# A change to a kernel

A Trainium2 kernel in Tile. Each change is traced through the code before it is run; then its result is given, and at the end why.

## The inputs

From the reference program:

~~~python
D_MODEL = 1024
BATCH = 1
SEQ = 1024
DEPTH = 2
N_A = max(1, DEPTH // 2)
N_B = DEPTH - N_A
HGRN_HEADS = 8
HGRN_DK = D_MODEL // HGRN_HEADS
HGRN_DV = D_MODEL // HGRN_HEADS
HGRN_FDIM = HGRN_HEADS * HGRN_DK
HGRN_CHUNK = 16
SB_HEADS = 8
SB_HEAD_DIM = 128
SB_DIM = SB_HEADS * SB_HEAD_DIM
SB_QBLOCK = 128
PEER_HEADS = 4
PEER_NKEYS = 128
PEER_N = PEER_NKEYS * PEER_NKEYS
PEER_DK = 256
PEER_TOPK = 16
PEER_TOKEN_BLOCK = 128
NORM_EPS = 1e-6
kernel_name = 'hgrn2_stickbreak_peer_yoco'
_drawn_inputs = setup_inputs
def setup_inputs(seed: int = 0) -> dict:
    key = jax.random.key(seed)
    ks = jax.random.split(key, 22)
    D = D_MODEL
    def nrm(k, shape, std):
        return jax.random.normal(k, shape, jnp.float32) * std
    return {
        'x': nrm(ks[0], (BATCH, SEQ, D), 1.0),
        'c': nrm(ks[1], (BATCH, D), 1.0),
        'ada_w': nrm(ks[2], (DEPTH, D, 6 * D), 0.5 * D ** -0.5),
        'ada_b': nrm(ks[3], (DEPTH, 6 * D), 0.02),
        'norm_mix_g': 1.0 + nrm(ks[4], (DEPTH, D), 0.02),
        'norm_ffn_g': 1.0 + nrm(ks[5], (DEPTH, D), 0.02),
        'hgrn_w_in': nrm(ks[6], (N_A, D, 2 * HGRN_FDIM + 2 * D), D ** -0.5),
        'hgrn_lb_logits': nrm(ks[7], (N_A + 1, HGRN_FDIM), 0.5),
        'hgrn_onorm_g': 1.0 + nrm(ks[8], (N_A, D), 0.02),
        'hgrn_w_out': nrm(ks[9], (N_A, D, D), D ** -0.5),
        'kv_ada_w': nrm(ks[10], (D, 2 * D), 0.5 * D ** -0.5),
        'kv_ada_b': nrm(ks[11], (2 * D,), 0.02),
        'kv_norm_g': 1.0 + nrm(ks[12], (D,), 0.02),
        'kv_w': nrm(ks[13], (D, 2 * SB_DIM), D ** -0.5),
        'sb_w_q': nrm(ks[14], (N_B, D, SB_DIM), D ** -0.5),
        'sb_w_out': nrm(ks[15], (N_B, SB_DIM, D), SB_DIM ** -0.5),
        'peer_w_q': nrm(ks[16], (DEPTH, D, PEER_HEADS * PEER_DK), D ** -0.5),
        'peer_subkeys': nrm(ks[17], (DEPTH, PEER_HEADS, 2, PEER_NKEYS, PEER_DK // 2), (PEER_DK // 2) ** -0.5),
        'peer_u': nrm(ks[18], (DEPTH, PEER_N, D), D ** -0.5),
        'peer_v': nrm(ks[19], (DEPTH, PEER_N, D), PEER_HEADS ** -0.5),
        'final_norm_g': 1.0 + nrm(ks[20], (D,), 0.02),
    }
def setup_inputs(seed=0):
    import zlib
    import numpy as np
    out = dict(_drawn_inputs(seed))
    spreads = {}
    factors = {'norm_mix_g': 6.387,
     'norm_ffn_g': 37.152,
     'hgrn_lb_logits': 3.934,
     'hgrn_onorm_g': 8.0,
     'kv_ada_b': 6.29,
     'kv_norm_g': 28.028,
     'final_norm_g': 8.099}
    for name, (base, spread) in spreads.items():
        noise = np.random.default_rng([zlib.crc32(name.encode()), seed]).standard_normal(out[name].shape)
        drawn = base * np.exp(spread * noise) if base else spread * noise
        out[name] = __import__('jax').numpy.asarray(drawn.astype(out[name].dtype))
    for name, factor in factors.items():
        out[name] = (out[name] * factor).astype(out[name].dtype)
    return out
~~~

## The kernel

This version passes the check below. Parts that the changes do not touch are left out, as marked.

~~~python
# ... lines 1 to 5 stand in the diff
from concourse import mybir
from concourse.masks import make_identity
from concourse._compat import with_exitstack
F32 = mybir.dt.float32
I32 = mybir.dt.int32
U32 = mybir.dt.uint32
AF = mybir.ActivationFunctionType
ALU = mybir.AluOpType
PSUM = bass.MemoryType.PSUM
DRAM = bass.MemoryType.DRAM
EPS = 1e-6
# ... lines 17 to 24 stand in the diff
@with_exitstack
def tile_model(ctx, tc, x, cin, small, ada, w_in, w_out, kvada, kvw, sbq, sbo, wq, subk, tab0, tab1, out):
    nc = tc.nc
    V, S, G, T = nc.vector, nc.scalar, nc.gpsimd, nc.tensor
    cp = ctx.enter_context(tc.tile_pool(name="cp", bufs=1))
    sp = ctx.enter_context(tc.tile_pool(name="sp", bufs=1))
# ... lines 31 to 37 stand in the diff
        seq[0] += 1
# ... lines 39 to 46 stand in the diff
    def at(t):
        tc.cur_priority = int(20 * t) + 10
    def sm(tag, shape, dt=F32, bufs=2):
        seq[0] += 1
        return sp.tile(list(shape), dt, tag=tag, name=f"{tag}_{seq[0]}", bufs=bufs)
    def bank(tag="ps"):
# ... lines 53 to 60 stand in the diff
        return t
    crow, trow = unit("wt", (128, 1024))[0:1, :], unit("wt", (128, 1024))[0:1, :]
    nc.sync.dma_start(out=crow, in_=cin)
    sml = cp.tile([128, small.shape[1]], F32, name="sml")
    nc.sync.dma_start(out=sml, in_=small)
    adab = sml[:, 8:104]
    nmg, nfg = sml[:, 104:120], sml[:, 120:136]
    kvg, kvb = sml[:, 136:144], sml[:, 144:160]
    fin = sml[:, 184:192]
    ong, lbl = sml[:, 160:168], sml[:, 168:184]
    ident = cp.tile([128, 128], F32, name="ident")
    make_identity(nc, ident)
    anti = cp.tile([128, 128], F32, name="anti")
    G.memset(anti, 0.0)
    G.affine_select(out=anti, in_=anti, compare_op=ALU.not_equal, fill=1.0, base=-127, pattern=[[1, 128]], channel_multiplier=1)
    ones = cp.tile([128, 128], F32, name="ones")
    G.memset(ones, 1.0)
    nhalf = cp.tile([128, GH, 8], F32, name="nhalf")
    G.memset(nhalf, -0.5)
    iota16 = cp.tile([128, 16], F32, name="iota16")
    G.iota(iota16, pattern=[[1, 16]], base=0, channel_multiplier=0, allow_small_or_imprecise_dtypes=True)
    amask = cp.tile([128, 128], F32, name="amask")
    G.memset(amask, 0.0)
    G.affine_select(out=amask, in_=amask, compare_op=ALU.is_gt, fill=BIG, base=-127, pattern=[[1, 128]], channel_multiplier=1)
    start = cp.tile([128, GH * 8, 16], F32, name="start")
# ... lines 86 to 90 left out
        G.affine_select(out=rq[:, :, j, :], in_=rq[:, :, j, :], compare_op=ALU.not_equal, fill=1.0, base=0, pattern=[[-32, 4], [-1, 32]], channel_multiplier=1)
    qmask = cp.tile([128, 4], F32, name="qmask")
    delta = cp.tile([128, 32], F32, name="delta")
    G.memset(delta, 0.0)
    for j in range(4):
        G.affine_select(out=delta, in_=delta, compare_op=ALU.not_equal, fill=1.0, base=-32 * j, pattern=[[-1, 32]], channel_multiplier=1)
    V.tensor_reduce(out=qmask, in_=rq[:, :, 0, :], axis=mybir.AxisListType.X, op=ALU.add)
    def zero_where(t, pattern, base, cm, op):
        G.affine_select(out=t, in_=t, compare_op=op, fill=0.0, base=base, pattern=pattern, channel_multiplier=cm)
    mk = []
    for lvl in range(3):
        m = sm("qr", [128, 128 * GMAX], bufs=1)[:, 0:128]
# ... lines 103 to 112 left out
            n = 128 // (2 * B)
            zero_where(z, [[-2 * B, n], [0, B]], 0, 1, ALU.is_ge)
            zero_where(z, [[2 * B, n], [0, B]], B - 1, -1, ALU.is_ge)
        mi = cp.tile([128, 128], I32, name=f"mk{lvl}")
        V.tensor_copy(mi, m)
        mk.append(mi)
    NSC = 2
    scTs = []
    for i in range(NSC):
        t = cp.tile([128, 128], F32, name=f"scT{i}")
# ... lines 123 to 128 stand in the diff
    for half in range(2):
        c = slice(512 * half, 512 * half + 512)
        ps = bank()
        T.matmul(ps, lhsT=ones[0:1, :], rhs=crow[:, c], start=True, stop=True)
        S.activation(act_c[:, c], ps, AF.Copy, scale=0.5)
    lb = cp.tile([128, 8], F32, name="lb")
    fb = cp.tile([128, 8], F32, name="fb")
    fa = cp.tile([128, 8], F32, name="fa")
    onh = cp.tile([128, 8], F32, name="onh")
    V.tensor_sub(lb, lbl[:, 0:8], lbl[:, 8:16])
    S.activation(lb, lb, AF.Sigmoid)
    V.tensor_scalar(out=fb, in0=lb, scalar1=-0.5, scalar2=0.5, op0=ALU.mult, op1=ALU.add)
    V.tensor_scalar(out=fa, in0=lb, scalar1=0.5, scalar2=0.5, op0=ALU.mult, op1=ALU.add)
    V.tensor_scalar_mul(onh, ong, 0.5)
# ... lines 143 to 148 stand in the diff
            w = unit(w, (128, 1024)) if isinstance(w, str) else w
            load(w, src_ap[g])
            V.scalar_tensor_tensor(w, w, 1.0, act_c, op0=ALU.mult, op1=ALU.mult, accum_out=acc[:, g:g + 1])
        V.tensor_add(dst[:, 0:n], acc[:, 0:n], bias)
    LATE = ["gv", "gv", "gu"]
    def mod(l, m, tags):
# ... lines 155 to 165 stand in the diff
        fold_gain(modc[l][:, 8:16], nmg[:, 8 * l:8 * l + 8])
    def mods_ffn(l):
        mod(l, 2, LATE)
        mod(l, 3, LATE)
        mod(l, 4, LATE)
        fold_gain(modc[l][:, 32:40], nfg[:, 8 * l:8 * l + 8])
    def mods_out(l):
        mod(l, 5, LATE)
    def rstd_of(src, scratch, tag):
        n = len(scratch)
        ss = sm(f"ss_{tag}", [128, 2])
        for i, t in enumerate(scratch):
            S.activation(t, src[:, 1024 // n * i:1024 // n * (i + 1)], AF.Square, accum_out=ss[:, i:i + 1])
        r = sm(f"rstd_{tag}", [128, 1])
        if n == 2:
            G.tensor_tensor(out=ss[:, 0:1], in0=ss[:, 0:1], in1=ss[:, 1:2], op=ALU.add)
        G.tensor_scalar(out=r, in0=ss[:, 0:1], scalar1=1.0 / 1024, scalar2=EPS, op0=ALU.mult, op1=ALU.add)
        G.tensor_tensor(out=r, in0=r, in1=nhalf[:, 0, 0:1], op=ALU.pow)
        return r
    def normed(h, dst):
        r = rstd_of(h, [dst], "mix")
        S.activation(dst, h, AF.Copy, scale=r)
        return dst
    def normed_blocks(blocks):
        return [normed(hts[b], t) for b, t in zip(blocks, parts(ktile()))]
    def norm_T(hs, dst, scale, shift, rev=False):
        for half in range(2):
            ps = bank()
            for j in range(4):
                k = 4 * half + j
                T.matmul(ps[:, 128 * j:128 * j + 128], lhsT=hs[:, 128 * k:128 * k + 128], rhs=anti if rev else ident, start=True, stop=True)
            for j in range(4):
# ... lines 198 to 210 stand in the diff
            S.copy(gsb, row_bcast(modc[l][:, 16:24], half, "ps"))
            ws = [wload(w_ap[4 * half + c]) for c in range(4)]
            for i, b in enumerate(blocks):
                at(t0 + (t1 - t0) * (half * n + i) / (2 * n))
                ps = bank()
                for c in range(4):
                    for k in range(8):
                        T.matmul(ps[:, blk(c)], lhsT=oT[:, k, blk(i)], rhs=ws[c][:, k, :], start=(k == 0), stop=(k == 7))
# ... lines 219 to 242 stand in the diff
            at(t0 + 0.67 * d * hd / 8)
            hgrn_head(n, hd, hT, oT, r8)
# ... lines 245 to 252 stand in the diff
        G.tensor_tensor(out=r, in0=r, in1=nhalf[:, 0:n, 0:4], op=ALU.pow)
        for i in range(n):
            ps = bank()
# ... lines 256 to 262 stand in the diff
        q1, q2, q3, q0, k0, P, kd, k1, vv, k2, k3 = (kt[:, i, 0:W] for i in range(11))
        thq, thf, thg = q1, q2, q3
        fg, kk, kT = k0, k1, P
        gt = oT[:, hd, 0:W]
        sq = k2
        for m in range(4):
            w = wload(w_in[hd, m])
            ps = bank("pj")
            pw = ps[:, 0:W]
            if m != 2:
                for k in range(8):
                    T.matmul(pw, lhsT=w[:, k, :], rhs=hT[:, k, 0:W], start=(k == 0), stop=(k == 7))
            else:
                for i in range(n):
                    for k in range(8):
                        T.matmul(ps[:, blk(i)], lhsT=hT[:, k, blk(i)], rhs=w[:, k, :], start=(k == 0), stop=(k == 7))
            if m == 0:
                S.activation(thf, pw, AF.Tanh, scale=0.5)
                S.activation(fg, thf, AF.Identity, scale=fb[:, hd:hd + 1], bias=fa[:, hd:hd + 1])
                V.tensor_scalar_max(fg, fg, lb[:, hd:hd + 1])
                S.activation(kk, fg, AF.Copy, scale=-0.5, bias=0.5)
                V.tensor_tensor_scan(out=P, data0=start[:, 0:8 * n].rearrange("p c j -> p (c j)"), data1=fg, initial=1.0, op0=ALU.max, op1=ALU.mult)
                V.reciprocal(out=kd, in_=P)
                V.tensor_tensor(out=kd, in0=kd, in1=kk, op=ALU.mult)
            elif m == 1:
                S.activation(thq, pw, AF.Tanh, scale=0.5)
# ... lines 289 to 295 left out
        F = sm("F", [128, 6, GH * 8], bufs=1)
# ... lines 297 to 300 left out
        G.tensor_tensor(out=L32[:, 0:4 * n], in0=Le, in1=Lo, op=ALU.mult)
        G.tensor_tensor(out=L64[:, 0:2 * n], in0=a32[:, :, 0], in1=a32[:, :, 1], op=ALU.mult)
        G.tensor_tensor(out=L128[:, 0:n], in0=a64[:, :, 0], in1=a64[:, :, 1], op=ALU.mult)
# ... lines 304 to 327 left out
        for i in range(n):
            T.transpose(pk[:, blk(i)], k3[:, blk(i)], ident)
        S.copy(kT, pk[:, 0:W])
        hp = bank("po")
        po, pss = hp[:, 0:384], hp[:, 384:384 + GH]
        for i in range(n):
            c = blk(i)
            c0 = slice(128 * i, 128 * i + 64)
            c1 = slice(128 * i + 64, 128 * i + 128)
            ps = bank()
            T.matmul(ps[:, 0:128], lhsT=kd[:, c], rhs=q0[:, c], start=True, stop=True)
            T.matmul(ps[:, 128:256], lhsT=k0[:, c], rhs=q0[:, c], start=True, stop=True)
            T.matmul(ps[:, 256:384], lhsT=k1[:, c], rhs=q1[:, c], start=True, stop=True)
            T.matmul(ps[0:64, 384:448], lhsT=k2[:, c0], rhs=q2[:, c1], start=True, stop=True)
            sT = scTs[sc_i[0] % NSC]
            sc_i[0] += 1
            for lvl in range(3):
                V.copy_predicated(sT, mk[lvl], ps[:, 128 * lvl:128 * lvl + 128])
            S.copy(sT[0:64, 64:128], ps[0:64, 384:448])
            T.matmul(po[:, c], lhsT=vv[:, c], rhs=sT, start=True, stop=False)
            T.matmul(po[:, c], lhsT=state[:, hd, :], rhs=q3[:, c], start=False, stop=True)
            pst = bank()[:, 0:128]
            T.matmul(pst, lhsT=kT[:, c], rhs=vv[:, c], start=True, stop=True)
            V.scalar_tensor_tensor(state[:, hd, :], state[:, hd, :], L128[:, i:i + 1], pst, op0=ALU.mult, op1=ALU.add)
        S.activation(sq, po[:, 0:W], AF.Square)
        V.scalar_tensor_tensor(oT[:, hd, 0:W], po[:, 0:W], onh[:, hd:hd + 1], gt, op0=ALU.mult, op1=ALU.mult)
# ... lines 354 to 374 stand in the diff
            ps = bank("pj")
            for k in range(8):
                T.matmul(ps[:, 0:128 * n], lhsT=w[:, k, :], rhs=hT[:, k, 0:128 * n], start=(k == 0), stop=(k == 7))
            qr = sm("qr", [128, 128 * GMAX], bufs=1)
            S.copy(qr[:, 0:128 * n], ps[:, 0:128 * n])
            ps = bank()
            for i in range(n):
                T.matmul(ps[:, blk(i)], lhsT=qr[:, blk(i)], rhs=skt[l][:, j, :], start=True, stop=True)
            for i in range(n):
# ... lines 384 to 397 stand in the diff
        V.match_replace(out=work, in_to_replace=val[:, 0:8], in_values=src, imm_value=NEG)
        V.max(out=val[:, 8:16], in_=work)
        V.max_index(out=idx[:, 8:16], in_max=val[:, 8:16], in_values=work)
    def pick(eg, h, s, ix):
        cand = sm("cand", [128, 16, 16], bufs=1)
        V.tensor_tensor(out=cand, in0=s[:, 0, :, None].to_broadcast([128, 16, 16]), in1=s[:, 1, None, :].to_broadcast([128, 16, 16]), op=ALU.add)
        src = cand.rearrange("p a b -> p (a b)")
        flat = sm("flat", [128, 16], U32)
        top16(eg[:, 1, 16 * h:16 * h + 16], flat, src, src)
        ixf, hlf = sm("ixf", [128, 2, 16]), sm("hlf", [128, 2, 16])
        V.tensor_copy(ixf, ix)
        hl = sm("hl", [128, 2, 16], U32)
        V.tensor_scalar(out=hl[:, 0], in0=flat, scalar1=4, op0=ALU.logical_shift_right, scalar2=None)
        V.tensor_scalar(out=hl[:, 1], in0=flat, scalar1=15, op0=ALU.bitwise_and, scalar2=None)
        V.tensor_copy(hlf, hl)
        oh = sm("oh", [128, 2, 16, 16], bufs=1)
        V.tensor_tensor(out=oh, in0=hlf[:, :, :, None].to_broadcast([128, 2, 16, 16]), in1=iota16[:, None, None, :].to_broadcast([128, 2, 16, 16]), op=ALU.is_equal)
# ... lines 415 to 423 stand in the diff
        V.tensor_tensor(out=best, in0=best, in1=mx[:, :, None].to_broadcast([128, 4, 16]), op=ALU.subtract)
        S.activation(best, best, AF.Exp)
        sm4 = sm("sm4", [128, 4])
        V.tensor_reduce(out=sm4, in_=best, axis=mybir.AxisListType.X, op=ALU.add)
        V.reciprocal(out=sm4, in_=sm4)
        V.tensor_tensor(out=best, in0=best, in1=sm4[:, :, None].to_broadcast([128, 4, 16]), op=ALU.mult)
# ... lines 430 to 519 stand in the diff
            ps = bank("pj")
# ... lines 521 to 527 stand in the diff
            at(t0 + d * (0.12 + 0.58 * hd / 8))
            kt = ktile()
            kh, vh, th, st = parts(kt)
            kh, vh = (t.rearrange("p (a t) -> p a t", a=8) for t in (kh, vh))
            for j, t, spill in ((hd, kh, kD), (8 + hd, vh, vD)):
                w = wload(kvw[j])
                if blocks[0] > 0:
                    nc.sync.dma_start(out=t[:, old, :], in_=spill[hd, :, old, :])
                ps = bank("pj")
                if j < 8:
                    for k in range(8):
                        T.matmul(ps[:, 0:W], lhsT=w[:, k, :], rhs=hT[:, k, 0:W], start=(k == 0), stop=(k == 7))
                else:
                    for i in range(n):
                        for k in range(8):
                            T.matmul(ps[:, blk(i)], lhsT=hT[:, k, blk(i)], rhs=w[:, k, :], start=(k == 0), stop=(k == 7))
                S.copy(t[:, r0:r0 + n, :], ps[:, 0:W].rearrange("p (i t) -> p i t", i=n))
                if blocks[-1] < 7:
                    nc.sync.dma_start(out=spill[hd, :, r0:r0 + n, :], in_=t[:, r0:r0 + n, :])
            for i, b in enumerate(blocks):
                attn_head(b, qT[:, hd, blk(i)], kh, vh, th, st)
        mix_out(qT, blocks, sbo, 1, t0 + 0.7 * d, t0 + 0.8 * d)
        route_group(1, blocks, t0 + 0.8 * d, t1)
    def attn_head(b, qT, kh, vh, th, st):
        n = b + 1
        L = 128 * n
        for h0 in range(0, n, 4):
            m = min(4, n - h0)
            ps = bank("pj")
            i0 = 7 - b + h0
            o = ps[:, 0:128 * m]
            T.matmul(o, lhsT=qT, rhs=kh[:, i0:i0 + m, :].rearrange("p a t -> p (a t)"), start=True, stop=(h0 > 0))
            if h0 == 0:
                T.matmul(ps[:, 0:128], lhsT=ident, rhs=amask, start=False, stop=True)
            S.activation(th[:, 128 * h0:128 * (h0 + m)], o, AF.Tanh, scale=0.5 / math.sqrt(128.0))
        V.memset(st[:, 0:1], 1.0)
        V.tensor_scalar(out=st[:, 1:L], in0=th[:, 0:L - 1], scalar1=-0.5, scalar2=0.5, op0=ALU.mult, op1=ALU.add)
        V.tensor_tensor_scan(out=st[:, 1:L], data0=st[:, 1:L], data1=ones[:, 0:1].to_broadcast([128, L - 1]), initial=1.0, op0=ALU.mult, op1=ALU.mult)
        V.scalar_tensor_tensor(th[:, :L], th[:, :L], 1.0, st[:, :L], op0=ALU.add, op1=ALU.mult)
        po = bank("po")
        for h0 in range(0, n, 4):
            m = min(4, n - h0)
            ps = bank()
            for j in range(m):
                T.transpose(ps[:, blk(j)], th[:, blk(h0 + j)], ident)
            S.copy(st[:, 128 * h0:128 * (h0 + m)], ps[:, 0:128 * m])
        for j in range(n):
            T.matmul(po[:, 0:128], lhsT=vh[:, 7 - b + j, :], rhs=st[:, blk(j)], start=(j == 0), stop=(j == n - 1))
        S.activation(qT, po[:, 0:128], AF.Copy, scale=0.5)
    def late_mods():
        mods_out(0)
# ... lines 579 to 593 stand in the diff
    mods_ffn(0)
    at(60)
# ... lines 596 to 616 stand in the diff
def chunked_cols(w):
    k, n = w.shape
    return w.T.reshape(n // 128, 128, 1024)
def cols(v):
    return v.reshape(-1, 128).T
def layout(x, c, ada_w, ada_b, norm_mix_g, norm_ffn_g, hgrn_w_in, hgrn_lb_logits, hgrn_onorm_g, hgrn_w_out,
           kv_ada_w, kv_ada_b, kv_norm_g, kv_w, sb_w_q, sb_w_out, peer_w_q, peer_subkeys, peer_u, peer_v, final_norm_g):
    small = np.concatenate([cols(c), cols(ada_b), cols(norm_mix_g), cols(norm_ffn_g), cols(kv_norm_g), cols(kv_ada_b),
                            cols(hgrn_onorm_g), cols(hgrn_lb_logits), cols(final_norm_g)], axis=1)
    win = chunked(hgrn_w_in[0]).reshape(4, 8, 128, 1024)[[1, 0, 2, 3]].transpose(1, 0, 2, 3)
    return [
# ... lines 628 to 631 left out
        (peer_u[0], peer_v[0]), (peer_u[1], peer_v[1]),
    ]
_NAMES = ["x", "c", "small", "ada", "w_in", "w_out", "kvada", "kvw", "sbq", "sbo", "wq", "subk", "tab0", "tab1"]
def build(nc, arrs):
    import concourse.tile as _tile
    feed, args = {}, []
    def put(name, a):
        a = np.ascontiguousarray(a)
        feed[f"in_{name}_dram"] = a
        return nc.dram_tensor(f"in_{name}_dram", a.shape, mybir.dt.from_np(a.dtype), kind="ExternalInput").ap()
    for name, a in zip(_NAMES, arrs):
# ... lines 643 to 646 left out
    args.append(nc.dram_tensor("out_0_dram", (1024, 1024), F32, kind="ExternalOutput").ap())
# ... lines 648 to 658 left out
~~~

## The check

Each version is built for the chip and then run in the instruction-level simulator with its race detector on. The run must end, and the outputs must be finite and agree with the reference within bounds. A version can fail by a data race, a semaphore race, a deadlock, NaN or inf, wrong values, a read of memory that it has not written, or a refusal by the build. The simulator fills memory that was never written with NaN and refuses most reads of bytes that still belong to an earlier tile. Tile gives a tile its slot at its first write; tiles of one tag take their slots in the order in which the code first writes them, while other ready work may be reordered; a deadlock over slots is found when the kernel is built.

## Change 1, to the kernel above

~~~diff
--- before.py
+++ after.py
@@ -1,5 +1,5 @@
 import math
-from contextlib import ExitStack
+from contextlib import ExitStack, nullcontext
 import numpy as np
 import concourse.bass as bass
 import concourse.tile as tile
@@ -17,8 +17,13 @@
 G0 = [[0, 1], [2, 3, 4], [5, 6, 7]]
 G1 = [[0, 1, 2, 3], [4, 5, 6, 7]]
 GH, GMAX = 3, 4
+TAIL = 2
+LEAD, LEAD_FROM = 3, 99
+ULEAD, RLEAD = 100, 60
+W4, SEL, RB = 4, 2, 2
 BIG = -1e30
 NEG = -3.0e38
+_stage = [lambda label: None]
 T0, PERIOD = 300.0, 205.0
 W0 = [(5, 280), (260, T0 + 2 * PERIOD - 40), (T0 + 1.6 * PERIOD, T0 + 5 * PERIOD - 100)]
 W1 = [(T0 + 4.1 * PERIOD, T0 + 7.8 * PERIOD), (T0 + 8.1 * PERIOD, T0 + 11.8 * PERIOD)]
@@ -31,7 +36,7 @@
     bp = ctx.enter_context(tc.tile_pool(name="bp", bufs=1))
     pp = ctx.enter_context(tc.tile_pool(name="pp", bufs=1, space=PSUM))
     dp = ctx.enter_context(tc.tile_pool(name="dp", bufs=1, space=DRAM))
-    BUFS = dict(wt=4, h=8, T=2, K=2, gu=4, gv=5, hn2=2, bc=2, bg=1, gs=1)
+    BUFS = dict(wt=4, h=8, T=2, K=2, gu=4, gv=5, hn2=2, bc=2, bg=1, gs=1, st=1)
     PBUFS = dict(ps=2, pj=2, po=1, pq=1)
     seq = [0]
     def unit(tag, shape=(128, 1024)):
@@ -39,8 +44,10 @@
         return bp.tile(list(shape), F32, tag=tag, name=f"{tag}_{seq[0]}", bufs=BUFS[tag])
     def ktile():
         return unit("K", (128, 11, 128 * GH))
-    def group_tile():
-        return unit("T", (128, 8, 128 * GMAX))
+    def group_tile(n=GMAX):
+        t = unit("T", (128, 1024 * GMAX))
+        spare = [t[:, 1024 * i:1024 * i + 1024] for i in range(n, GMAX)]
+        return t[:, 0:1024 * n].rearrange("p (k t) -> p k t", k=8), spare
     def parts(t):
         f = t.rearrange("p a w -> p (a w)")
         return [f[:, 1024 * i:1024 * i + 1024] for i in range(4)]
@@ -53,8 +60,16 @@
         seq[0] += 1
         return pp.tile([128, 512], F32, tag=tag, name=f"{tag}_{seq[0]}", bufs=PBUFS[tag])
     last = {}
+    def after(key):
+        return tc.issue_after(last[key]) if key in last else nullcontext()
     def load(dst, ap):
         last["load"] = nc.sync.dma_start(out=dst, in_=ap).ins
+    def hold(ap, places):
+        if not places:
+            return wload(ap)
+        t = places.pop(0)
+        load(t, ap)
+        return t.rearrange("p (k n) -> p k n", k=8)
     def wload(ap, tag="wt", shape=(128, 8, 128)):
         t = unit(tag, shape)
         load(t if len(shape) == 2 else t.rearrange("p k n -> p (k n)"), ap)
@@ -123,6 +138,11 @@
         G.memset(t, 0.0)
         scTs.append(t)
     hts = [unit("h") for _ in range(8)]
+    def row_bcast(col, half, tag):
+        ps = bank(tag)
+        for k in range(4):
+            T.matmul(ps[:, 128 * k:128 * k + 128], lhsT=col[:, 4 * half + k:4 * half + k + 1].to_broadcast([128, 128]), rhs=ident, start=True, stop=True)
+        return ps
     S.activation(trow, crow, AF.Tanh, scale=0.5)
     V.scalar_tensor_tensor(crow, trow, 1.0, crow, op0=ALU.add, op1=ALU.mult)
     act_c = unit("hn2")
@@ -143,6 +163,7 @@
     modc = [cp.tile([128, 48], F32, name=f"modc{l}") for l in range(2)]
     modk = cp.tile([128, 16], F32, name="modk")
     def mod_cols(dst, src_ap, n, bias, tags):
+        _stage[0]('mod')
         acc = sm("macc", [128, 16])
         for g in range(n):
             w = tags[g % len(tags)]
@@ -155,11 +176,6 @@
         mod_cols(modc[l][:, 8 * m:8 * m + 8], ada[l, 8 * m:8 * m + 8], 8, adab[:, 48 * l + 8 * m:48 * l + 8 * m + 8], tags)
     def fold_gain(scale, gain):
         V.scalar_tensor_tensor(scale, scale, 1.0, gain, op0=ALU.add, op1=ALU.mult)
-    def row_bcast(col, half, tag):
-        ps = bank(tag)
-        for k in range(4):
-            T.matmul(ps[:, 128 * k:128 * k + 128], lhsT=col[:, 4 * half + k:4 * half + k + 1].to_broadcast([128, 128]), rhs=ident, start=True, stop=True)
-        return ps
     def mods_mix(l, tags):
         mod(l, 0, tags[:8])
         mod(l, 1, tags[-8:])
@@ -198,13 +214,14 @@
                 k = 4 * half + j
                 src = ps[:, 128 * j:128 * j + 128]
                 if j % 2:
-                    S.activation(dst[:, k, :], src, AF.Identity, scale=scale[:, k:k + 1], bias=shift[:, k:k + 1])
+                    last["norm"] = S.activation(dst[:, k, :], src, AF.Identity, scale=scale[:, k:k + 1], bias=shift[:, k:k + 1]).ins
                 else:
                     V.tensor_scalar(out=dst[:, k, :], in0=src, scalar1=scale[:, k:k + 1], scalar2=shift[:, k:k + 1], op0=ALU.mult, op1=ALU.add)
     def blk(i):
         return slice(128 * i, 128 * i + 128)
     def mix_out(oT, blocks, w_ap, l, t0, t1):
         n = len(blocks)
+        _stage[0](f"M{l}{blocks}")
         for half in range(2):
             at(t0 + (t1 - t0) * half / 2)
             gsb = unit("gs", (128, 512))
@@ -219,24 +236,27 @@
                 V.tensor_tensor(out=ps, in0=gsb, in1=ps, op=ALU.mult)
                 hh = hts[b][:, 512 * half:512 * half + 512]
                 V.tensor_tensor(out=hh, in0=hh, in1=ps, op=ALU.add)
-    state = cp.tile([128, 8, 128], F32, name="state")
+    state = unit("st", (128, 8, 128))
     G.memset(state, 0.0)
     R = {}
     sc_i = [0]
     def hgrn_group(blocks, t0, t1):
         at(t0)
         d = t1 - t0
+        _stage[0](f"H{blocks}")
         n = len(blocks)
-        hT = group_tile()
+        hT, _ = group_tile(n)
         for b in blocks:
             if b in G0[0]:
                 load(hts[b], x[blk(b), :])
             else:
                 with tc.issue_after(last["w_in"]):
                     load(hts[b], x[blk(b), :])
-        for i, hs in enumerate(normed_blocks(blocks)):
+        with after("norm0"):
+            hss = normed_blocks(blocks)
+        for i, hs in enumerate(hss):
             norm_T(hs, hT[:, :, blk(i)], modc[0][:, 8:16], modc[0][:, 0:8])
-        oT = group_tile()
+        oT, spare = group_tile(n)
         last["w_in"] = last["load"]
         r8 = sm("r8", [128, GH, 8])
         for hd in range(8):
@@ -245,8 +265,89 @@
             if hd % 4 == 3:
                 norm_heads(n, hd // 4, oT, r8)
         last["w_in"] = last["load"]
-        mix_out(oT, blocks, w_out, 0, t0 + 0.67 * d, t0 + 0.8 * d)
-        route_group(0, blocks, t0 + 0.8 * d, t1)
+        mix_route(oT, blocks, spare, t0 + 0.67 * d, t1)
+    def mix_route(oT, blocks, spare, t0, t1):
+        _stage[0](f"M0{blocks}")
+        n = len(blocks)
+        d = t1 - t0
+        when = [t0 + d * (0.2 + 0.8 * i / n) for i in range(n)]
+        at(t0)
+        if 0 not in skt:
+            skt[0] = bp.tile([128, 8, 128], F32, tag="skt", name="skt0", bufs=1)
+            nc.sync.dma_start(out=skt[0], in_=subk[0])
+        hT, spare2 = group_tile(n)
+        held = spare + spare2 + parts(ktile())
+        early_ws = []
+        if blocks == G0[0]:
+            work = [hts[7 - i] for i in range(n)]
+            early_ws = hts[2:6]
+        else:
+            p = parts(ktile())
+            work = p[:n]
+            held += hts[blocks[-1] + 1:] + p[n:]
+            early_ws = held[8:]
+        ws = []
+        def part_mix(half, i):
+            b = blocks[i]
+            ps = bank()
+            for c in range(4):
+                for k in range(8):
+                    T.matmul(ps[:, blk(c)], lhsT=oT[:, k, blk(i)], rhs=ws[c][:, k, :], start=(k == 0), stop=(k == 7))
+            V.tensor_tensor(out=ps, in0=gsb[half], in1=ps, op=ALU.mult)
+            hh = hts[b][:, 512 * half:512 * half + 512]
+            V.tensor_tensor(out=hh, in0=hh, in1=ps, op=ALU.add)
+        gsb = []
+        early = 1 if len(held) >= 8 else n
+        for half in range(2):
+            at(t0)
+            g = unit("gs", (128, 512))
+            S.copy(g, row_bcast(modc[0][:, 16:24], half, "ps"))
+            gsb.append(g)
+            ws[:] = [hold(w_out[4 * half + c], early_ws if half else []) for c in range(4)]
+            if half == 0:
+                for i in range(n):
+                    part_mix(0, i)
+        for i in range(early):
+            part_mix(1, i)
+        wqs = []
+        for j in range(8):
+            at(when[0])
+            wqs.append(hold(wq[0, j], held))
+        last["wq"] = last["load"]
+        for i, b in enumerate(blocks):
+            _stage[0](f"M0{blocks}")
+            if early <= i + 1 < n:
+                at(when[i] + 0.1 * d / n)
+                part_mix(1, i + 1)
+            _stage[0](f"R0[{b}]")
+            at(when[i])
+            with after("norm") if i else nullcontext():
+                hs = normed(hts[b], work[i])
+            norm_T(hs, hT[:, :, blk(i)], modc[0][:, 32:40], modc[0][:, 24:32])
+            if i == 0:
+                last["norm0"] = last["norm"]
+                norm00.append(last["norm"])
+            sc = work[i].rearrange("p (j m) -> p j m", j=8)
+            for j in range(8):
+                ps = bank("pj")
+                for k in range(8):
+                    T.matmul(ps[:, 0:128], lhsT=wqs[j][:, k, :], rhs=hT[:, k, blk(i)], start=(k == 0), stop=(k == 7))
+                qr = sm("qr", [128, 128 * GMAX], bufs=1)
+                S.copy(qr[:, 0:128], ps[:, 0:128])
+                ps = bank()
+                T.matmul(ps[:, 0:128], lhsT=qr[:, 0:128], rhs=skt[0][:, j, :], start=True, stop=True)
+                S.copy(sc[:, j], ps[:, 0:128])
+            with after("best") if i else nullcontext():
+                best_of(0, b, sc)
+    def best_of(l, b, sc):
+        eg = sm("eg", [128, 2, 64], bufs=GMAX + 1)
+        for j in range(8):
+            if j % 2 == 0:
+                s, ix = sm("s", [128, 2, 16]), sm("ix", [128, 2, 16], U32)
+            top16(s[:, j % 2, :], ix[:, j % 2, :], sc[:, j], sc[:, j])
+            if j % 2:
+                pick(eg, j // 2, s, ix)
+        R[l, b] = eg
     def norm_heads(n, half, oT, r8):
         r = r8[:, 0:n, 4 * half:4 * half + 4]
         V.tensor_scalar(out=r, in0=r, scalar1=1.0 / 128, scalar2=EPS, op0=ALU.mult, op1=ALU.add)
@@ -256,7 +357,7 @@
             for j in range(4):
                 T.matmul(ps[:, blk(j)], lhsT=r8[:, i, 4 * half + j:4 * half + j + 1].to_broadcast([128, 128]), rhs=ident, start=True, stop=True)
             o = oT[:, 4 * half:4 * half + 4, blk(i)]
-            V.tensor_tensor(out=o, in0=o, in1=ps.rearrange("p (a t) -> p a t", a=4), op=ALU.mult)
+            last["tail"] = V.tensor_tensor(out=o, in0=o, in1=ps.rearrange("p (a t) -> p a t", a=4), op=ALU.mult).ins
     def hgrn_head(n, hd, hT, oT, r8):
         W = 128 * n
         kt = ktile()
@@ -354,21 +455,19 @@
         for i in range(n):
             T.matmul(pss[:, i:i + 1], lhsT=sq[:, blk(i)], rhs=ones[:, 0:1], start=True, stop=True)
         V.tensor_copy(r8[:, 0:n, hd], pss[:, 0:n])
-    skt = {}
+    skt, norm00 = {}, []
     def route_group(l, blocks, t0, t1):
         at(t0)
+        _stage[0](f"R{l}{blocks}")
         n = len(blocks)
         if l not in skt:
             skt[l] = bp.tile([128, 8, 128], F32, tag="skt", name=f"skt{l}", bufs=1)
             nc.sync.dma_start(out=skt[l], in_=subk[l])
-        hT = group_tile()
+        hT, _ = group_tile()
         for i, hs in enumerate(normed_blocks(blocks)):
             norm_T(hs, hT[:, :, blk(i)], modc[l][:, 32:40], modc[l][:, 24:32])
-        if blocks == G0[0] and l == 0:
-            sc = [hts[7 - i].rearrange("p (j m) -> p j m", j=8) for i in range(n)]
-        else:
-            t = ktile().rearrange("p a w -> p (a w)")
-            sc = [t[:, 1024 * i:1024 * i + 1024].rearrange("p (j m) -> p j m", j=8) for i in range(n)]
+        t = ktile().rearrange("p a w -> p (a w)")
+        sc = [t[:, 1024 * i:1024 * i + 1024].rearrange("p (j m) -> p j m", j=8) for i in range(n)]
         for j in range(8):
             at(t0 + 0.4 * (t1 - t0) * j / 8)
             w = wload(wq[l, j])
@@ -384,14 +483,7 @@
                 S.copy(sc[i][:, j], ps[:, blk(i)])
         for i, b in enumerate(blocks):
             at(t0 + (t1 - t0) * (0.1 + 0.9 * i / n))
-            eg = sm("eg", [128, 2, 64], bufs=GMAX + 2)
-            for j in range(8):
-                if j % 2 == 0:
-                    s, ix = sm("s", [128, 2, 16]), sm("ix", [128, 2, 16], U32)
-                top16(s[:, j % 2, :], ix[:, j % 2, :], sc[i][:, j], sc[i][:, j])
-                if j % 2:
-                    pick(eg, j // 2, s, ix)
-            R[l, b] = eg
+            best_of(l, b, sc[i])
     def top16(val, idx, src, work):
         V.max(out=val[:, 0:8], in_=src)
         V.max_index(out=idx[:, 0:8], in_max=val[:, 0:8], in_values=src)
@@ -415,9 +507,16 @@
         V.tensor_tensor(out=oh, in0=oh, in1=ixf[:, :, None, :].to_broadcast([128, 2, 16, 16]), op=ALU.mult)
         e12 = sm("e12", [128, 2, 16])
         V.tensor_reduce(out=e12, in_=oh, axis=mybir.AxisListType.X, op=ALU.add)
-        V.scalar_tensor_tensor(eg[:, 0, 16 * h:16 * h + 16], e12[:, 0], 128.0, e12[:, 1], op0=ALU.mult, op1=ALU.add)
+        last["best"] = V.scalar_tensor_tensor(eg[:, 0, 16 * h:16 * h + 16], e12[:, 0], 128.0, e12[:, 1], op0=ALU.mult, op1=ALU.add).ins
     def peer_route(l, b):
         eg = R[l, b]
+        eu = sm("eu", [128, 4, 16], I32, bufs=RB)
+        ids = eg[:, 0, :].rearrange("p (h k) -> p h k", h=4)
+        if l + b == 0:
+            for j in range(4):
+                V.tensor_copy(eu[:, j], ids[:, j])
+        else:
+            V.tensor_copy(eu, ids)
         best = eg[:, 1, :].rearrange("p (h k) -> p h k", h=4)
         mx = sm("mx", [128, 4])
         V.tensor_copy(mx, best[:, :, 0])
@@ -430,90 +529,128 @@
         ps = bank("pq")
         for q in range(4):
             T.matmul(ps[:, 64 * q:64 * q + 64], lhsT=rq[:, q].rearrange("t j u -> t (j u)"), rhs=eg[:, 0, :], start=True, stop=True)
-        eu = sm("eu", [128, 4, 16], I32)
-        ev = sm("ev", [128, 4, 16], I32)
-        V.tensor_copy(eu, eg[:, 0, :].rearrange("p (h k) -> p h k", h=4))
+        ev = sm("ev", [128, 4, 16], I32, bufs=RB)
         p4 = ps[:, 0:256].rearrange("p (q h i) -> p q h i", q=4, h=4)
         for j in range(4):
             r = slice(32 * j, 32 * j + 32)
             V.tensor_copy(ev[r], p4[r, :, j, :])
-        gq = sm("gq", [128, 4, 16, 4])
+        gq = sm("gq", [128, 4, 16, 4], bufs=RB)
         V.tensor_tensor(out=gq, in0=best[:, :, :, None].to_broadcast([128, 4, 16, 4]), in1=qmask[:, None, None, :].to_broadcast([128, 4, 16, 4]), op=ALU.mult)
         return eu, ev, gq
-    hn2s, bcs, gates = {}, {}, {}
-    def full_row(l, c, tag):
+    hn2s, bcs, gates, routes, w4s, v_done, finrow = {}, {}, {}, {}, {}, [], []
+    def full_row(col, tag):
         t = unit(tag)
         for half in range(2):
-            S.copy(t[:, 512 * half:512 * half + 512], row_bcast(modc[l][:, c:c + 8], half, "pq"))
+            S.copy(t[:, 512 * half:512 * half + 512], row_bcast(col, half, "pq"))
         return t
     def peer_rows(l):
         bcs[l] = []
         for c in (32, 24):
-            bcs[l].append(full_row(l, c, "bc"))
+            bcs[l].append(full_row(modc[l][:, c:c + 8], "bc"))
     def peer_input(l, b):
         h = hts[b]
         hn2 = unit("hn2")
         V.scalar_tensor_tensor(hn2, h, rstd_of(h, [hn2], "ffn"), bcs[l][0], op0=ALU.mult, op1=ALU.mult)
         V.tensor_tensor(out=hn2, in0=hn2, in1=bcs[l][1], op=ALU.add)
         hn2s[l, b] = hn2
-    def peer(l, b, nxt):
-        t0 = T0 + PERIOD * (8 * l + b)
-        eu, ev, gq = routes.pop((l, b))
-        u_tab, v_tab = tab0 if l == 0 else tab1
+    def peer_u(l, b, i, order=0):
+        n = 8 * l + b
+        _stage[0](f"U{l}_{b}")
+        eu, ev, gq = routes[l, b]
+        u_tab = tab0[0] if l == 0 else tab1[0]
         hn2 = hn2s[l, b]
-        va = pp.tile([128, 1024], F32, tag="va", name=f"va_{l}_{b}", bufs=1)
-        for i in range(16):
-            at(t0 + PERIOD * i / 16)
-            hid = sm("hid", [128, 4], bufs=2)
-            for j in range(4):
-                u = unit("gu")
-                G.indirect_dma_start(out=u, out_offset=None, in_=u_tab, in_offset=bass.IndirectOffsetOnAxis(ap=eu[:, j, i:i + 1], axis=0))
-                V.scalar_tensor_tensor(u, u, 1.0, hn2, op0=ALU.mult, op1=ALU.mult, accum_out=hid[:, j:j + 1])
-            wt = sm("w", [128, 4], bufs=1)
+        c0, nc_ = (0, 16) if order else (i, 4)
+        if order:
+            hids = [sm("hid", [128, 4, 4], bufs=4) for _ in range(4)]
+            seq_u = [(k, j) for j in range(4) for k in range(16)]
+        else:
+            hids = [sm("hid", [128, 4, 4], bufs=4)]
+            seq_u = [(k, j) for k in range(i, i + 4) for j in range(4)]
+        for m, (k, j) in enumerate(seq_u):
+            at(T0 + PERIOD * (n + (c0 + m / 4) / 16) - ULEAD)
+            u = unit("gu")
+            with tc.issue_after(v_done[-1 - LEAD]) if len(v_done) > LEAD and n >= LEAD_FROM else nullcontext():
+                G.indirect_dma_start(out=u, out_offset=None, in_=u_tab, in_offset=bass.IndirectOffsetOnAxis(ap=eu[:, j, k:k + 1], axis=0))
+            hid = hids[(k - c0) // 4]
+            V.scalar_tensor_tensor(u, u, 1.0, hn2, op0=ALU.mult, op1=ALU.mult, accum_out=hid[:, k % 4, j:j + 1])
+        for c, hid in enumerate(hids):
+            i = c0 + 4 * c
+            wt = sm("w", [128, 4, 4], bufs=2)
             S.activation(wt, hid, AF.Gelu)
-            w4 = sm("w4", [128, 4, 4], bufs=2)
-            V.tensor_tensor(out=w4, in0=wt[:, :, None].to_broadcast([128, 4, 4]), in1=gq[:, :, i, :], op=ALU.mult)
-            ps = bank("pq")
-            for j in range(4):
-                T.matmul(ps[32 * j:32 * j + 32, 0:4], lhsT=delta, rhs=w4[:, j, :], start=True, stop=True)
-            sel = sm("sel", [128, 4, 32], bufs=2)
-            V.tensor_tensor(out=sel, in0=delta[:, None, :].to_broadcast([128, 4, 32]), in1=ps[:, 0:4, None].to_broadcast([128, 4, 32]), op=ALU.mult)
+            w4 = sm("w4", [128, 4, 4, 4], bufs=W4)
+            V.tensor_tensor(out=w4, in0=wt.rearrange("p i j -> p j i")[:, :, :, None].to_broadcast([128, 4, 4, 4]), in1=gq[:, :, i:i + 4, :], op=ALU.mult)
+            w4s[l, b, i] = w4
+    def peer_sel(l, b, i):
+        w4 = w4s.pop((l, b, i))
+        ps = bank("pq")
+        for j in range(4):
+            T.matmul(ps[32 * j:32 * j + 32, 0:16], lhsT=delta, rhs=w4[:, j].rearrange("p i q -> p (i q)"), start=True, stop=True)
+        sel = sm("sel", [128, 16, 32], bufs=SEL)
+        V.tensor_tensor(out=sel, in0=delta[:, None, :].to_broadcast([128, 16, 32]), in1=ps[:, 0:16, None].to_broadcast([128, 16, 32]), op=ALU.mult)
+        return sel
+    vas = {}
+    def peer_v(l, b, i0):
+        n = 8 * l + b
+        _stage[0](f"P{l}_{b}")
+        eu, ev, gq = routes[l, b]
+        v_tab = tab0[1] if l == 0 else tab1[1]
+        if i0 == 0:
+            vas[0] = pp.tile([128, 1024], F32, tag="va", name=f"va_{l}_{b}", bufs=1)
+        va = vas[0]
+        at(T0 + PERIOD * (n + i0 / 16))
+        sel = peer_sel(l, b, i0)
+        for i in range(i0, i0 + 4):
+            at(T0 + PERIOD * (n + i / 16))
             vs = []
             for q in range(4):
-                v = unit("gv")
-                G.indirect_dma_start(out=v, out_offset=None, in_=v_tab, in_offset=bass.IndirectOffsetOnAxis(ap=ev[:, q, i:i + 1], axis=0))
+                v = unit("gv" if n < 15 or i % 2 == 0 else "gu")
+                vg = G.indirect_dma_start(out=v, out_offset=None, in_=v_tab, in_offset=bass.IndirectOffsetOnAxis(ap=ev[:, q, i:i + 1], axis=0))
                 vs.append(v)
-            for half in range(2):
-                for q in range(4):
-                    T.matmul(va[32 * q:32 * q + 32, 512 * half:512 * half + 512], lhsT=sel[:, q, :], rhs=vs[q][:, 512 * half:512 * half + 512], start=(i == 0), stop=(i == 15))
-            if nxt and i == 7:
-                at(t0 + 0.8 * PERIOD)
-                if nxt[1] == 0:
-                    peer_rows(1)
-                peer_input(*nxt)
-                routes[nxt] = peer_route(*nxt)
-        at(t0 + PERIOD)
+            v_done.append(vg.ins)
+            for q0 in (0, 2):
+                for half in range(2):
+                    for q in (q0, q0 + 1):
+                        T.matmul(va[32 * q:32 * q + 32, 512 * half:512 * half + 512], lhsT=sel[:, 4 * (i - i0) + q, :], rhs=vs[q][:, 512 * half:512 * half + 512], start=(i == 0), stop=(i == 15))
+        if i0 < 12:
+            return
+        at(T0 + PERIOD * (n + 1))
+        routes.pop((l, b))
         if b == 0:
-            gates[l] = full_row(l, 40, "bg")
+            gates[l] = full_row(modc[l][:, 40:48], "bg")
         h = hts[b]
         for half in range(2):
             c = slice(512 * half, 512 * half + 512)
             V.tensor_tensor(out=va[:, c], in0=gates[l][:, c], in1=va[:, c], op=ALU.mult)
             V.tensor_tensor(out=h[:, c], in0=h[:, c], in1=va[:, c], op=ALU.add)
+        if l == 1:
+            _stage[0](f"F{b}")
+            r = rstd_of(h, [va], "out")
+            V.scalar_tensor_tensor(h, h, r, finrow[0], op0=ALU.mult, op1=ALU.mult)
+            nc.sync.dma_start(out=out[blk(b), :], in_=h)
+    def peer_start(l, b):
+        at(T0 + PERIOD * (8 * l + b) - ULEAD - RLEAD)
+        _stage[0](f"U{l}_{b}")
+        if b == 0:
+            peer_rows(l)
+        if l == b == 1:
+            finrow.append(full_row(fin, "st"))
+        peer_input(l, b)
+        routes[l, b] = peer_route(l, b)
     kD = dp.tile([8, 128, 8, 128], F32, name="kD")
     vD = dp.tile([8, 128, 8, 128], F32, name="vD")
     def attn_group(blocks, t0, t1):
         at(t0)
         d = t1 - t0
+        _stage[0](f"A{blocks}")
         n = len(blocks)
         W = 128 * n
         r0 = 7 - blocks[-1]
         old = slice(r0 + n, 8)
         hs = normed_blocks(blocks)
-        hT = group_tile()
+        hT, _ = group_tile()
         for i in range(n):
             norm_T(hs[i], hT[:, :, blk(i)], modc[1][:, 8:16], modc[1][:, 0:8])
-        qT = group_tile()
+        qT, _ = group_tile()
         for j in range(8):
             at(t0 + d * (0.02 + 0.09 * j / 8))
             w = wload(sbq[j])
@@ -521,7 +658,7 @@
             for k in range(8):
                 T.matmul(ps[:, 0:W], lhsT=w[:, k, :], rhs=hT[:, k, 0:W], start=(k == 0), stop=(k == 7))
             S.copy(qT[:, j, 0:W], ps[:, 0:W])
-        hT = group_tile()
+        hT, _ = group_tile()
         for i in range(n):
             norm_T(hs[i], hT[:, :, blk(n - 1 - i)], modk[:, 8:16], modk[:, 0:8], rev=True)
         for hd in range(8):
@@ -579,15 +716,14 @@
         mod_cols(modk, kvada, 16, kvb, LATE)
         fold_gain(modk[:, 8:16], kvg)
         mods_mix(1, LATE)
-        mods_ffn(1)
-        mods_out(1)
-    def final(b):
-        h = hts[b]
-        r = rstd_of(h, [bank("pq"), bank("pq")], "out")
-        for half in range(2):
-            c = slice(512 * half, 512 * half + 512)
-            V.scalar_tensor_tensor(h[:, c], h[:, c], r, row_bcast(fin, half, "pq"), op0=ALU.mult, op1=ALU.mult)
-        nc.sync.dma_start(out=out[128 * b:128 * b + 128, :], in_=h)
+        mod(1, 2, LATE)
+        for m in range(3, 6 - TAIL):
+            mod(1, m, LATE)
+    def tail_mods():
+        with after("tail"), after("wq"):
+            for m in range(6 - TAIL, 6):
+                mod(1, m, LATE)
+            fold_gain(modc[1][:, 32:40], nfg[:, 8:16])
     at(0)
     mods_mix(0, ["gv"] * 5 + ["gu"] * 3 + hts[2:] + parts(ktile())[:2])
     at(30)
@@ -596,21 +732,24 @@
     late_mods()
     for grp, w in zip(G0, W0):
         hgrn_group(grp, *w)
-    def expert_block(l, b):
-        peer(l, b, (l, b + 1) if b < 7 else (1, 0) if l == 0 else None)
-        if l == 1:
-            final(b)
-    at(T0 + 20)
-    peer_rows(0)
-    peer_input(0, 0)
-    routes = {(0, 0): peer_route(0, 0)}
-    for b in range(8):
-        expert_block(0, b)
-        for grp, (t0, t1) in zip(G1, W1):
-            if grp[-1] == b:
-                attn_group(grp, t0, t1)
-    for b in range(8):
-        expert_block(1, b)
+        if grp is G0[0]:
+            at(240)
+            tail_mods()
+    order = [(l, b) for l in range(2) for b in range(8)]
+    with tc.issue_after(norm00[0]):
+        peer_start(*order[0])
+    peer_u(*order[0], 0, 1)
+    peer_start(*order[1])
+    for n, (l, b) in enumerate(order):
+        for i in range(0, 16, 4):
+            peer_v(l, b, i)
+            if n < 15:
+                peer_u(*order[n + 1], i)
+            if i == 4 and n < 14:
+                peer_start(*order[n + 2])
+        for grp, w in zip(G1, W1):
+            if l == 0 and grp[-1] == b:
+                attn_group(grp, *w)
 def chunked(w):
     k, n = w.shape
     return w.reshape(8, 128, n // 128, 128).transpose(2, 1, 0, 3).reshape(n // 128, 128, 1024)
~~~

### Trace

1. Hunks in order.
- Imports, constants (W4=4, SEL=2, RB=2, LEAD_FROM=99), `_stage` no-op.
- BUFS gains `st=1`; `state` moves from cp to tag st.
- `group_tile(n)`: T tile becomes [128,4096], view [128,8,128n], spare chunks n..3.
- `after`, `hold`: issue ordering; weights loaded into given places.
- `row_bcast` moved; `last[...]` records.
- `hgrn_group` calls the new `mix_route` (tags skt, T, K, gs, wt, qr, ps, pj; tiles hts); `best_of` with eg bufs 5, previously 6.
- `route_group` always uses a ktile.
- `peer_route`: eu written earlier, bufs RB.
- `peer` split into `peer_u`, `peer_sel`, `peer_v`, `peer_start`: hid [128,4,4] x4, w x2, w4 [128,4,4,4] x4, sel [128,16,32] x2; final norm folded in; `finrow` on tag st.
- `late_mods` shortened, `tail_mods` added; new main loop.

2. Space, per partition. state moves, 4096 B, no growth. sel 2x512 to 2x2048: +3072. w4 128 to 1024: +896. hid 32(64 padded) to 256: about +200. w about +100. eg 6x512 to 5x512: -512. Net about +3.7 KiB. Large tags: wt 16, h 32, T 32, K 33, gu 16, gv 20, hn2 8, bc 8, bg 4, gs 2, skt 4, state 4 = 179 KiB. cp: sml 0.75, ident/anti/ones/amask 2, start 1.5, rq about 2, mk 1.5, scT 1, small about 1: about 10. sp after the change: qr 2, oh 2, cand 1, eg 2.5, gq 2, eu/ev 1, sel 4, w4 1, F 0.6, e12/ixf/hlf/hl/s/ix 1.5, rest about 1: about 18.7. Total about 207.5 KiB against about 208 KiB usable (the Trainium skill, SBUF — State Buffer). In bytes: 183296 + about 10000 + about 19100 = about 212400 of about 212,800. The rq shape and lines 86-90, 289-300 are left out, so the sum cannot be closed; it does not show an overflow. PSUM: ps 2, pj 2, po 1, pq 1, va 2 = 8 banks, unchanged.

3. `mix_route`, group [0,1], n=2. T holds oT and the new hT; the first hT is dead after the heads. held = 2+2+4 = 8, early=1. early_ws = hts[2:6], work = hts[7], hts[6]. Are these tiles needed? x loads into hts[2..4] come later in program order and carry a WAR on `part_mix(1,1)`; hts[5..7] likewise. Half 0 uses four wt slots, half 1 pops hts[2..5]. Eight wq pops empty held exactly. No overlap of spare with the oT view: view ends at 2048, spare starts at 2048.

4. Group [2,3,4], n=3. held = 1+1+4, plus hts[5:8] and p[3] = 10; early_ws = held[8:] = hts[7], p[3], a copy of two entries. Half 1 weights: hts[7], p[3], wt, wt. wq takes held[0:8], ending at hts[5], hts[6]; disjoint. The two wt weights stay until `part_mix(1,2)`, but no wload lies between. Two K tiles are live, matching K=2.

5. Group [5,6,7]. held = 6 + p[3] = 7, early=n=3, early_ws empty. All `part_mix(1,i)` are traced before the wq loads; wq[7] falls to `wload` once held is empty, and wt frees after those mixes. gs=1: the half-1 copy waits on half-0 readers, all traced before it. No cycle.

6. Work buffer: `normed` writes work[i], `norm_T` reads it, then `S.copy(sc[:, j], ...)` overwrites it; tracked WAR. `after("norm")`, `after("norm0")`, `after("best")` all name instructions traced earlier, so the edges point backwards.

7. mods. `tail_mods` does mod(1,4), fold of [32:40], mod(1,5); `late_mods` does mod(1,2), mod(1,3). All of the removed `mods_ffn(1)` and `mods_out(1)` is covered, fold after mod 4. Readers (`mix_out` l=1, `route_group` 1, `peer_rows(1)`, and `full_row(modc[l][:, 40:48], "bg")` in `peer_v`) are traced later. `act_c` holds an hn2 slot until `tail_mods` ends; hn2(0,0) takes the other slot, hn2(0,1) waits. `tail_mods` waits on the first group's tail and wq load and on gv/gu slots; gu tiles of `peer_u(0,0)` come after it in tag order. Nothing in `tail_mods` needs peer work, so this resolves.

8. eg with 5 slots. Eight layer-0 eg tiles are traced before any `peer_route`. eg(0,5) needs eg(0,0) released by `peer_route(0,0)`, which depends on group 0 only. eg(0,6) needs route(0,1): eu/ev/gq slot 2, free. eg(0,7) needs route(0,2), which needs slot 0: `peer_v(0,0)` must finish, including `full_row(...,"bg")` and pq banks. pq order: route(0,1), sel(0,0,0), sel(0,0,4), route(0,2), sel(0,0,8), ...

9. Follow that pq order. `peer_start(*order[n+2])` is traced at i==4 of block n, while route n still has gathers at i=8..15 reading `ev` and route n+1 is live. eu, ev, gq have RB=2 slots. ev(0,2) needs the slot of ev(0,0), released only after `indirect_dma_start(... ev[:, q, i:i+1])` for i=15. In `peer_route(0,2)`: `ps = bank("pq")`, matmuls write it, then `V.tensor_copy(ev[r], p4[...])` reads it into ev(0,2). The pq bank (1 slot) is held until that copy runs. `peer_sel(0,0,8)` takes `bank("pq")` next in tag order and so waits for that copy.

10. Do the v gathers for i=8..15 need sel(0,0,8)? Gathers read only ev, but each needs a gv slot (5). Gathers at i=8 take four slots, i=9 q=0 the fifth; these are released by matmuls with `lhsT=sel[:, 4*(i-i0)+q, :]`, needing sel(0,0,8). So gather (9,1) waits on sel(0,0,8), which waits on pq, which waits on the ev(0,2) copy, which waits on gather (15,3) releasing ev(0,0). A cycle, if route(0,2) is traced at n=0, i=4.

11. Check the loop: `peer_start(*order[0])`, `peer_start(*order[1])` before it; at n=0, i=4, `if i == 4 and n < 14: peer_start(*order[n + 2])` gives (0,2). `peer_v(0,0,8)` follows. ev tiles: (0,0) slot 0, (0,1) slot 1, (0,2) needs one back. ev(0,1) is read only in `peer_v(0,1,·)`, later still, whose sel needs pq tiles later in order. The slot is given at first write of ev(0,2), the copy out of ps, and the pq tile was written by the rq matmuls before sel(0,0,8) by tag order. The matmuls need eg(0,2) only. No line breaks the cycle: `ev = sm("ev", [128, 4, 16], I32, bufs=RB)` with RB=2.

12. A second instance: hn2(0,2) needs hn2(0,0), released after `peer_u(0,0)`, which is complete; no issue. eu(0,2) frees likewise; gq(0,0) is read only in `peer_u(0,0)`; free. Only ev closes the loop.

13. Remaining places, briefly. `rstd_of(h, [va], "out")` writes fp32 across two PSUM banks from ScalarE after the VectorE reads; n=1 path reads ss[:,0:1], written. `finrow` on st waits for state, released after the last hgrn head. hid order=1: four tiles in four slots, each column written before Gelu. w4: four slots, consumed per `peer_v`. sel matmuls write 16 columns per quadrant with start=True.

14. Ranking. The ev/pq/gv cycle of steps 9-11 is certain on every schedule and is a slot deadlock, found at build. A space refusal (step 2) is possible but not shown, with about 400 B of uncertain margin. Forecast: the build reports a deadlock over slots.

Verdict before the run: it deadlocks (chance of passing: 7 in 100).

### Result

The version deadlocked.

~~~text
DeadlockException: Deadlock detected!
Tile gv_1449_8071 (needed by I-8074, InstDMACopy from kernel.py::607) is waiting for a slot of tag 'gv' of pool 'bp' (bufs=5); all of that tag's slots are held by gv_1444_8043, gv_1445_8047, gv_1446_8051, gv_1447_8055, gv_1448_8067.
Tile w4_1478_8222 (needed by I-8223, InstTensorTensor from kernel.py::581) is waiting for a slot of tag 'w4' of pool 'sp' (bufs=4); all of that tag's slots are held by w4_1347_7593, w4_1349_7597, w4_1395_7816, w4_1432_8004.
Tile pq_1442_8036 (needed by I-8037, InstMatmult from kernel.py::587) is waiting for a slot of tag 'pq' of pool 'pp' (bufs=1); all of that tag's slots are held by pq_1439_8024.
Tile ev_1440_8029 (needed by I-8030, InstTensorCopy from kernel.py::536) is waiting for a slot of tag 'ev' of pool 'sp' (bufs=2); all of that tag's slots are held by ev_1272_7252, ev_1357_7622.
Tile w_1554_8614 (needed by I-8615, InstActivation from kernel.py::579) is waiting for a slot of tag 'w' of pool 'sp' (bufs=2); all of that tag's slots are held by w_1477_8220, w_1517_8425.
Tile gq_1601_8834 (needed by I-8835, InstTensorTensor from kernel.py::538) is waiting for a slot of tag 'gq' of pool 'sp' (bufs=2); all of that tag's slots are held by gq_1358_7627, gq_1441_8034.
Tile gu_1699_9341 (needed by I-9344, InstDMACopy from kernel.py::573) is waiting for a slot of tag 'gu' of pool 'bp' (bufs=4); all of that tag's slots are held by gu_1695_9321, gu_1696_9326, gu_1697_9331, gu_1698_9336.
Tile hid_1694_9320 (needed by I-9325, InstTensorScalarPtr from kernel.py::575) is waiting for a slot of tag 'hid' of pool 'sp' (bufs=4); all of that tag's slots are held by hid_1537_8533, hid_1574_8721, hid_1620_8939, hid_1657_9131.
Tile hn2_1907_10380 (needed by I-10382, InstActivation from kernel.py::194) is waiting for a slot of tag 'hn2' of pool 'bp' (bufs=2); all of that tag's slots are held by hn2_1593_8806, hn2_1750_9593.
[cut]
~~~

## Trying a fix

Steps 9 to 11 found this. ev_1440 and pq_1439 belong to peer_route(0,2), pq_1442 to sel(0,0,8), gv_1449 to the gather for i=9, q=1. The repair must trace peer_start(n+2) after every read of ev(n); i == 12 does so without space.

~~~diff
--- before.py
+++ after.py
@@ -746,5 +746,5 @@
             if n < 15:
                 peer_u(*order[n + 1], i)
-            if i == 4 and n < 14:
+            if i == 12 and n < 14:
                 peer_start(*order[n + 2])
         for grp, w in zip(G1, W1):
~~~

At i == 12 all gathers and sel tiles of block n are traced before peer_route(n+2), so ev(n) frees without any later pq tile. Routes and hn2 still exist before peer_u(n+2) is traced. eg(0,7) now waits for block 0, which needs group 0 only, so no new cycle appears. Slot counts stay as they were. What remains is the tight SBUF total, the va scratch across two banks and faults that the early stop hid. Chance of passing: 77 in 100.

The patched version passed the check.

The run confirms that moving the call cures the fault with every slot count kept; it was not run on a chip. Given up: the earlier place of `peer_start(n+2)` in the code. Its pq tile now follows those of the sel tiles for i0 = 8 and 12, though work of it that is ready may still be reordered. "The repair must trace peer_start(n+2) after" is too strong: a third `ev` slot would also break the cycle, if space for its 256 B a partition can be found, untested. "needs group 0 only" is false: block 0's gv and gu tiles also follow those of `late_mods` and `tail_mods`.

## Why change 1 failed

A tile keeps its slot until its last use, and tiles of one tag are first written in code order. A writer that waits for a slot while its source fills a one-slot tag therefore stops every later tile of that tag until the slot is free. Here the slot of ev(0,0) is freed only by gathers that wait, through gv, for such a later pq tile. In the kernel before the change, `peer` traced only the next block's route at `i == 7`, so two ev slots covered the running block and the next one.

On a chip. The build stops while the instructions are being ordered, so no program exists and nothing reaches a chip.

The trace in hindsight. Steps 9 to 11 decided it.

Step 12 agrees with the message: gq_1441 of route (0,2) holds a slot, and the only cycle in the printed lines runs through ev. Step 8 is false in saying that eg(0,7) waits until `peer_v(0,0)` finishes, including `full_row(..., "bg")`. The slot of ev(0,0) is released by its last gather, and eg(0,2) is released by its own readers (the `eu` copy, the `best` operations, the `rq` matmuls and the `gq` product); the copy into `ev` reads PSUM, not `eg`. Step 7 puts the fold between mod(1,4) and mod(1,5); `tail_mods` folds after both, which changes no value.

Step 2 rested on left-out lines and guessed sizes. The patched version keeps all those sizes and passed, so the space fits, and the places of step 13 passed the check with it. No second fault showed.

To carry over. When a software pipeline starts a stage earlier, count the live tiles of each tag at that point against `bufs`. Where the waiting tile's writer reads a tile of another tag, that tile keeps its slot too: check whether the readers that would free the awaited slot need a later tile of that other tag.
